# A change to a kernel

A Trainium2 kernel in Tile. Each change is traced through the code before it is run; then its result is given, and at the end why.

## The inputs

From the reference program:

~~~python
D_MODEL = 2048
BATCH = 1
SEQ = 256
DEPTH = 1
ATTN_HEADS = 8
HEAD_DIM = 128
ATTN_WIDTH = ATTN_HEADS * HEAD_DIM
CONV_WIDTH = D_MODEL // 2
CONV_K = 3
MOBA_BLOCK = 256
MOBA_TOP_K = 3
QUERY_CHUNK = 64
D_FF = 4 * D_MODEL
PLE_DIM = 256
RMS_EPS = 1e-6
IN_SIZES = (ATTN_WIDTH, ATTN_WIDTH, ATTN_WIDTH, CONV_WIDTH, CONV_WIDTH, CONV_WIDTH, D_MODEL, D_MODEL)
IN_COLS = sum(IN_SIZES)
kernel_name = 'hybrid_moba_shortconv_block'
_drawn_inputs = setup_inputs
def setup_inputs(seed: int = 0) -> dict:
    key = jax.random.key(seed)
    ks = jax.random.split(key, 16)
    f32 = jnp.float32
    def nrm(k, shape, scale):
        return jax.random.normal(k, shape, f32) * scale
    def gain(k, shape):
        return 1.0 + 0.05 * jax.random.normal(k, shape, f32)
    return {
        'x': nrm(ks[0], (BATCH, SEQ, D_MODEL), 1.0),
        'p': nrm(ks[1], (DEPTH, BATCH, SEQ, PLE_DIM), 1.0),
        'g_mix': gain(ks[2], (DEPTH, D_MODEL)),
        'w_in': nrm(ks[3], (DEPTH, D_MODEL, IN_COLS), D_MODEL ** -0.5),
        'g_q': gain(ks[4], (DEPTH, HEAD_DIM)),
        'g_k': gain(ks[5], (DEPTH, HEAD_DIM)),
        'w_conv': nrm(ks[6], (DEPTH, CONV_K, CONV_WIDTH), CONV_K ** -0.5),
        'w_attn_out': nrm(ks[7], (DEPTH, ATTN_WIDTH, D_MODEL), ATTN_WIDTH ** -0.5),
        'w_conv_out': nrm(ks[8], (DEPTH, CONV_WIDTH, D_MODEL), CONV_WIDTH ** -0.5),
        'w_o': nrm(ks[9], (DEPTH, D_MODEL, D_MODEL), D_MODEL ** -0.5),
        'g_mlp': gain(ks[10], (DEPTH, D_MODEL)),
        'w_up': nrm(ks[11], (DEPTH, D_MODEL, D_FF), D_MODEL ** -0.5),
        'w_down': nrm(ks[12], (DEPTH, D_FF, D_MODEL), D_FF ** -0.5),
        'g_ple': gain(ks[13], (DEPTH, D_MODEL)),
        'w_ple_gate': nrm(ks[14], (DEPTH, D_MODEL, D_MODEL), D_MODEL ** -0.5),
        'w_ple_proj': nrm(ks[15], (DEPTH, PLE_DIM, D_MODEL), PLE_DIM ** -0.5),
    }
def setup_inputs(seed=0):
    import zlib
    import numpy as np
    out = dict(_drawn_inputs(seed))
    spreads = {}
    factors = {'g_q': 8.0, 'g_k': 8.0, 'g_ple': 23.076}
    for name, (base, spread) in spreads.items():
        noise = np.random.default_rng([zlib.crc32(name.encode()), seed]).standard_normal(out[name].shape)
        drawn = base * np.exp(spread * noise) if base else spread * noise
        out[name] = __import__('jax').numpy.asarray(drawn.astype(out[name].dtype))
    for name, factor in factors.items():
        out[name] = (out[name] * factor).astype(out[name].dtype)
    return out
~~~

## The kernel

This version passes the check below.

~~~python
from contextlib import ExitStack
import concourse.bass as bass
import concourse.tile as tile
from concourse import mybir
from concourse.masks import make_causal_mask, make_identity
from concourse._compat import with_exitstack
F32 = mybir.dt.float32
F32R = mybir.dt.float32r
BF16 = mybir.dt.bfloat16
AF = mybir.ActivationFunctionType
ALU = mybir.AluOpType
AX = mybir.AxisListType
PSUM = bass.MemoryType.PSUM
N_SLOT = 44
N_PART = 8
P = 128
S = 256
D = 2048
NT = S // P
HEADS = 8
HD = 128
CW = 512
KU = 4
UNIT = 2048
HALF = UNIT // 2
EPS = 1e-6
SCALE = HD ** -0.5
MASKED = -3.0e38
G_MIX, G_MLP, G_PLE, G_Q, G_K, W_CONV = 0, 16, 32, 48, 49, 50
N_VEC = W_CONV + 24
@with_exitstack
def hybrid_block_kernel(ctx: ExitStack, tc: tile.TileContext, ins: dict, out: bass.AP):
    nc = tc.nc
    const = ctx.enter_context(tc.tile_pool(name="const", bufs=1))
    wp = ctx.enter_context(tc.tile_pool(name="wp", bufs=N_PART))
    bp = ctx.enter_context(tc.tile_pool(name="bp", bufs=N_SLOT))
    sm = ctx.enter_context(tc.tile_pool(name="sm", bufs=2))
    pp = ctx.enter_context(tc.tile_pool(name="pp", bufs=1, space=PSUM))
    dram = ctx.enter_context(tc.tile_pool(name="dram", bufs=1, space=bass.MemoryType.DRAM))
    def slot(shape, dtype, name):
        return bp.tile(shape, dtype, tag="slot", name=name)
    banks = {"acc": [0, 1, 2, 3, 4, 5], "tr": [6, 7]}
    def psum(kind, shape, name):
        i = banks[kind].pop(0)
        banks[kind].append(i)
        return pp.tile(shape, F32, tag=f"b{i}", name=name)
    def bank(name):
        return psum("acc", [P, CW], name)
    ordered = [False]
    last_split = {}
    def behind(ins):
        prev = last_split[ins.ins.engine]
        order = mybir.DependencyInfo(mybir.DependencyClass.NoSync, mybir.DependencyReason.DATA)
        tc.add_manual_dep(ins.ins, prev, order, reason="behind")
    def inorder(ins):
        return tc.keep_in_program_order(ins) if ordered[0] else ins
    def act(*args, **kw):
        return inorder(nc.scalar.activation(*args, **kw))
    def mm(*args, **kw):
        return inorder(nc.tensor.matmul(*args, **kw))
    ordered_loads = [True]
    def load(*args):
        dma = nc.sync.dma_start(*args)
        return tc.keep_in_program_order(dma) if ordered[0] or ordered_loads[0] else dma
    class vec_ops:
        def __getattr__(self, name):
            return lambda *args, **kw: inorder(getattr(nc.vector, name)(*args, **kw))
    dve = vec_ops()
    vec = const.tile([P, N_VEC], F32, name="vec")
    nc.scalar.dma_start(vec, ins["vec"])
    zero = const.tile([P, CW], BF16, name="zero")
    dve.memset(zero, 0.0)
    idle = psum("tr", [P, CW], "idle")
    for _ in range(9):
        mm(idle, zero[:, :P], zero, start=True, stop=True)
    half = const.tile([P, 8], F32, name="half")
    dve.memset(half, -0.5)
    warm = const.tile([P, 8], F32, name="warm")
    act(warm, half, AF.Copy)
    ident = const.tile([P, P], F32, name="ident")
    make_identity(nc, ident)
    ones = const.tile([P, P], F32, name="ones")
    nc.gpsimd.memset(ones, 1.0)
    mask = slot([P, 3, P], F32, "mask")
    make_causal_mask(nc, mask[:, 0, :], MASKED)
    nc.gpsimd.memset(mask[:, 1, :], 0.0)
    make_causal_mask(nc, mask[:, 2, :], MASKED)
    def col(i):
        return vec[:, i:i + 1]
    def rsqrt_mean(dst, sumsq, n, k):
        dve.tensor_scalar(dst, sumsq, 1.0 / n, EPS, op0=ALU.mult, op1=ALU.add)
        nc.gpsimd.tensor_tensor(dst, dst, half[:, :k], op=ALU.pow)
    def high(hi, src):
        act(hi, src, AF.Copy)
    def low(lo, src, hi):
        dve.tensor_sub(lo, src, hi.bitcast(F32))
    def split(hi, lo, src, gain=None):
        if gain is None:
            pair = act(hi, src, AF.Copy), dve.tensor_sub(lo, src, hi.bitcast(F32))
            last_split.update((i.ins.engine, i.ins.name) for i in pair)
        else:
            act(hi, src, AF.Copy, scale=gain)
            dve.scalar_tensor_tensor(lo, src, gain, hi.bitcast(F32), op0=ALU.mult, op1=ALU.subtract)
    def xsplit(xs, k, src, gain=None, room=None):
        x = slot([P, 2, S], F32R, "x") if room is None else room
        split(x[:, 0, :], x[:, 1, :], src, gain)
        xs[k] = x
    pending = []
    def run_pending(n):
        for _ in range(min(n, len(pending))):
            pending.pop(0)()
    def split_half(raw, step=HALF, between=None):
        hi = wp.tile([P, HALF], F32R, tag="hi", name="w_hi")
        lo = wp.tile([P, HALF], F32R, tag="lo", name="w_lo")
        for i in range(0, HALF, step):
            if between:
                between(i // step)
            split(hi[:, i:i + step], lo[:, i:i + step], raw[:, i:i + step])
        return hi, lo
    def load_unit(w):
        raw = wp.tile([P, UNIT], F32, tag="raw", name="raw", bufs=4)
        load(raw, w)
        return [split_half(raw[:, h * HALF:(h + 1) * HALF]) for h in range(2)]
    def load_half(w):
        raw = wp.tile([P, HALF], F32, tag="raw", name="raw", bufs=4)
        load(raw, w)
        return split_half(raw)
    def load_rows(w):
        raw = wp.tile([P, UNIT], F32, tag="raw", name="raw", bufs=4)
        load(raw.rearrange("p (n f) -> p n f", n=4), w.rearrange("n p f -> p n f"))
        src = raw.rearrange("p (n k m) -> p k n m", n=4, k=KU)
        halves = []
        for h in range(2):
            hi = wp.tile([P, HALF], F32R, tag="hi", name="w_hi")
            lo = wp.tile([P, HALF], F32R, tag="lo", name="w_lo")
            view = [t.rearrange("p (k n m) -> p k n m", n=4, k=2) for t in (hi, lo)]
            for j in range(2):
                split(view[0][:, j], view[1][:, j], src[:, 2 * h + j])
            halves.append((hi, lo))
        return halves
    def rows(units, xs, name, pops=1):
        nu = len(units)
        ps = [bank(f"ps_{name}_{t}") for t in range(NT)]
        for u, unit in enumerate(units):
            wt = unit()
            for j in range(KU):
                k = KU * u + j
                hi, lo = (p[:, (j % 2) * CW:(j % 2 + 1) * CW] for p in wt[j // 2])
                for t in range(NT):
                    xh, xl = (xs[k][:, i, t * P:(t + 1) * P] for i in range(2))
                    mm(ps[t], xh, hi, start=k == 0, stop=False)
                    mm(ps[t], xh, lo, start=False, stop=False)
                    mm(ps[t], xl, hi, start=False, stop=k == KU * nu - 1)
            run_pending(pops)
        return ps
    def qkv(c, loader=load_unit):
        return [lambda u=u: loader(ins["w_qkv"][c, u]) for u in range(4)]
    def tiles(wname, n, us=range(4)):
        w = ins[wname]
        return [lambda u=u: load_rows(w[n:n + 4, :, u * CW:(u + 1) * CW]) for u in us]
    def tile_of(wt, part, i):
        return wt[i // 8][part][:, (i % 8) * P:(i % 8 + 1) * P]
    def cols(wt, xs, name, at=0, nk=16, flush=None, ps=None):
        ps = bank(f"ps_{name}") if ps is None else ps
        def high(k):
            mm(ps, tile_of(wt, 0, at + k), xs[k].rearrange("p a s -> p (a s)"), start=k == 0, stop=k == nk - 1)
        for k in range(nk - 1):
            if k == flush:
                run_pending(len(pending))
            high(k)
        for k in range(nk):
            mm(ps[:, S:], tile_of(wt, 1, at + k), xs[k][:, 0, :], start=False, stop=False)
        high(nk - 1)
        return ps
    def summed(wt, xs, name, at=0, nk=16):
        ps = bank(f"ps_{name}")
        for k in range(nk):
            for part, i in ((0, 0), (0, 1), (1, 0)):
                mm(ps[:, :S], tile_of(wt, part, at + k), xs[k][:, i, :], start=(k, part, i) == (0, 0, 0), stop=k == nk - 1 and part == 1)
        return ps
    def total(dst, ps):
        act(dst, ps[:, S:], AF.Copy)
        dve.tensor_add(dst, ps[:, :S], dst)
    def temp(name):
        return sm.tile([P, S], F32, tag="temp", name=name, bufs=10)
    def square_sum(ss, i, src):
        if i == 0:
            act(ss, src, AF.Square)
        else:
            sq = slot([P, 2, S], F32, "sq")
            act(sq, src, AF.Square)
            dve.tensor_add(ss, ss, sq)
    def rstd_columns(ss, name, n=2):
        ps = psum("tr", [P, NT], f"ps_ss_{name}")
        for t in range(NT):
            for i in range(n):
                mm(ps[:, t:t + 1], ss[:, i, t * P:(t + 1) * P], ones[:, 0:1], start=i == 0, stop=i == n - 1)
        rstd = const.tile([P, NT], F32, name=f"rstd_{name}")
        rsqrt_mean(rstd, ps, D, NT)
        return rstd
    def one_part(ss):
        dve.tensor_add(ss[:, 0, :], ss[:, 0, :], ss[:, 1, :])
    def rstd_diag(rstd, name):
        diag = slot([P, NT, P], F32, f"diag_{name}")
        for t in range(NT):
            dve.tensor_scalar_mul(diag[:, t, :], ident, rstd[:, t:t + 1])
        return diag
    def rstd_rows(diag, name, tag="rstd_row"):
        ps = psum("tr", [P, S], f"ps_rstd_{name}")
        mm(ps, ones, diag.rearrange("p t s -> p (t s)"), start=True, stop=True)
        row = const.tile([P, S], F32, tag=tag, name=f"rstd_row_{name}")
        act(row, ps, AF.Copy)
        return row
    xT, st0, xraw = {}, {}, {}
    ss0 = slot([P, 2, S], F32, "ss0")
    def load_x(u, k=None):
        if u not in xraw:
            xraw[u] = slot([P, 2, S], F32, f"x_{u}")
        src = ins["xT"][u].rearrange("p (k s) -> p k s", s=S)
        if k is None:
            load(xraw[u], src)
        else:
            load(xraw[u][:, k, :], src[:, k, :])
    def first_chunks(chunks, names):
        ps = [[bank(f"ps_{name}_{t}") for t in range(NT)] for name in names]
        wt, raw = {}, {}
        ordered[0] = True
        def load_w(k, c):
            raw[k, c] = slot([P, CW], F32, "raw_first")
            load(raw[k, c], ins["w_qkv"][chunks[c], k // KU][:, k % KU * CW:(k % KU + 1) * CW])
        def product(c, k):
            hi, lo = (p[:, k % 2 * CW:(k % 2 + 1) * CW] for p in wt[c, k // 2])
            for i, w in ((0, hi), (0, lo), (1, hi)):
                for t in range(NT):
                    mm(ps[c][t], xT[k][:, i, t * P:(t + 1) * P], w, start=k == 0 and (i, w) == (0, hi), stop=k == 15 and i == 1)
        def parts(c, k):
            if k % 2 == 0:
                wt[c, k // 2] = tuple(wp.tile([P, HALF], F32R, tag=n, name=f"w_{n}") for n in ("hi", "lo"))
            return [p[:, k % 2 * CW:(k % 2 + 1) * CW] for p in wt[c, k // 2]]
        def load_k(k):
            if k == 0:
                load_w(0, 0)
                load_x(0, 0)
                load_w(0, 1)
                load_w(0, 2)
                load_x(0, 1)
            elif k < 16:
                for c in range(3):
                    load_w(k, c)
                if k % 2 == 1 and k < 15:
                    load_x(k // 2 + 1)
        for k in range(4):
            load_k(k)
        for k in range(16):
            load_k(k + 4)
            src, gain = xraw[k // 2][:, k % 2, :], col(G_MIX + k)
            x = xT[k] = slot([P, 2, S], F32R, "x")
            w = [parts(c, k) for c in range(3)]
            if k < 4:
                high(w[0][0], raw[k, 0])
                dve.tensor_scalar(x[:, 0, :], src, gain, None, op0=ALU.mult)
                low(w[0][1], raw[k, 0], w[0][0])
                dve.scalar_tensor_tensor(x[:, 1, :], src, gain, x[:, 0, :].bitcast(F32), op0=ALU.mult, op1=ALU.subtract)
            else:
                split(x[:, 0, :], x[:, 1, :], src, gain)
            for c in range(k < 4, 3):
                split(w[c][0], w[c][1], raw[k, c])
            if k % 2 == 1:
                square_sum(ss0, k // 2, xraw[k // 2])
            if k == 12:
                st0["gains"] = rstd_diag(vec[:, G_Q:G_Q + 2], "gains")
            if k < 12:
                for c in range(3):
                    product(c, k)
        for c in range(3):
            for k in range(12, 16):
                product(c, k)
            if c == 0:
                st0["col"] = rstd_columns(ss0, "mix")
                gains = rstd_rows(st0["gains"], "gains", "gains")
                st0["gains"] = gains.rearrange("p (i d) -> p i d", d=HD)
        ordered[0] = False
        return ps
    qs, ks, vs = {}, {}, {}
    def tokens(ps, name):
        parts = []
        for t in range(NT):
            raw = slot([P, CW], F32, f"{name}_{t}")
            act(raw, ps[t], AF.Copy, scale=st0["col"][:, t:t + 1])
            parts.append(raw)
        return parts
    def qk_evac(ps, name):
        parts = tokens(ps, name)
        ssq = sm.tile([P, NT, 4], F32, tag="ssqh", name=f"ssq_{name}")
        for t in range(NT):
            junk = sm.tile([P, HD], F32, tag="junk", name="junk", bufs=1)
            for h in range(4):
                act(junk, parts[t][:, h * HD:(h + 1) * HD], AF.Square, accum_out=ssq[:, t, h:h + 1])
        rinv = sm.tile([P, NT, 4, 1], F32, tag="rinvh", name=f"rinv_{name}")
        rsqrt_mean(rinv.rearrange("p t h o -> p (t h o)"), ssq.rearrange("p t h -> p (t h)"), HD, NT * 4)
        for t in range(NT):
            for h in range(4):
                x = parts[t][:, h * HD:(h + 1) * HD]
                dve.scalar_tensor_tensor(x, x, rinv[:, t, h, :], st0["gains"][:, name[0] == "k", :], op0=ALU.mult, op1=ALU.mult)
        rows_out = turned_room(f"turned_{name}")
        for t in range(NT):
            turn_out(rows_out[t * P:(t + 1) * P, :], parts[t])
        return rows_out
    def turn_out(dst, src, room=None):
        blocks = slot(src.shape, F32, "blocks") if room is None else room
        dve.transpose(blocks, src)
        nc.gpsimd.dma_start(dst, blocks if len(dst.shape) == 2 else blocks.rearrange("t (h c) -> t h c", c=S))
    def turn_in(dst, src):
        blocks = src.rearrange("(a i) (n b j) -> b i n a j", i=32, b=4, j=32)
        for b in range(4):
            nc.gpsimd.dma_start(dst[b * 32:(b + 1) * 32].rearrange("i n (a j) -> i n a j", j=32), blocks[b])
    def turned_room(name, tokens=S, columns=CW):
        return dram.tile([tokens, columns], F32, name=name)
    attnT, heads = {}, {}
    def head(h):
        c = h // 4
        o = (h % 4) * HD
        st = {}
        def fetch():
            st["qk"] = slot([P, 2, S], F32, f"qkT_{h}")
            for i, src in enumerate((qs[c], ks[c])):
                turn_in(st["qk"][:, i:i + 1, :], src[:, o:o + HD])
        def scores():
            if h % 4 < 3:
                heads[h + 1][0]()
            qk = st["qk"]
            ps = psum("tr", [P, 3, P], f"ps_s_{h}")
            mm(ps[:, 0, :], qk[:, 0, :P], qk[:, 1, :P], start=True, stop=True)
            mm(ps[:, 1:3, :], qk[:, 0, P:], qk[:, 1, :], start=True, stop=True)
            s = slot([P, 3, P], F32, f"s_{h}")
            dve.scalar_tensor_tensor(s, ps, SCALE, mask, op0=ALU.mult, op1=ALU.add)
            nmax = sm.tile([P, NT], F32, tag="nmax", name=f"nmax_{h}")
            den = sm.tile([P, NT], F32, tag="den", name=f"den_{h}")
            for t, part in enumerate((s[:, 0, :], s[:, 1:3, :].rearrange("p a b -> p (a b)"))):
                dve.tensor_reduce(nmax[:, t:t + 1], part, axis=AX.X, op=ALU.max, negate=True)
                act(part, part, AF.Exp, bias=nmax[:, t:t + 1], accum_out=den[:, t:t + 1])
            dve.reciprocal(den, den)
            dve.tensor_scalar_mul(s[:, 0, :], s[:, 0, :], den[:, 0:1])
            dve.tensor_scalar_mul(s[:, 1:3, :], s[:, 1:3, :], den[:, 1:2])
            out = turned_room(f"turned_p_{h}", P, 3 * P)
            turn_out(out, s.rearrange("p a b -> p (a b)"))
            st["pT"] = slot([P, 3, P], F32, f"pT_{h}")
            turn_in(st["pT"], out)
        def values():
            pT = st["pT"]
            ps = psum("tr", [P, S], f"ps_o_{h}")
            mm(ps, vs[c][0][:, o:o + HD], pT[:, 0:2, :], start=True, stop=False)
            mm(ps[:, P:], vs[c][1][:, o:o + HD], pT[:, 2, :], start=False, stop=True)
            xsplit(attnT, h, ps)
        heads[h] = fetch, scores, values
    for c in range(2):
        if c == 0:
            ps_q, ps_k, ps_v = first_chunks((0, 2, 4), ("q0", "k0", "v0"))
            qs[c], ks[c] = qk_evac(ps_q, "q0"), qk_evac(ps_k, "k0")
            vs[c] = tokens(ps_v, "v0")
        else:
            ps_q = rows(qkv(1), xT, "q1")
            ordered_loads[0] = False
            qs[c] = qk_evac(ps_q, "q1")
            ks[c] = qk_evac(rows(qkv(3), xT, "k1"), "k1")
            vs[c] = tokens(rows(qkv(5), xT, "v1"), "v1")
        for h in range(4 * c, 4 * c + 4):
            head(h)
        heads[4 * c][0]()
        none = lambda: None
        if c == 0:
            pending.extend((none,) * 6 + (heads[0][1], none, none, none, heads[0][2], heads[1][1]))
            pending.extend((heads[2][1], none, none, heads[3][1], heads[1][2], none))
        else:
            for h in range(4, 8):
                pending.extend((heads[h][1], heads[h - 2][2], none))
            pending.extend((heads[6][2], lambda: conv(0), lambda: conv(1), heads[7][2], lambda: conv(2), lambda: conv(3)))
    convT, turned_c = {}, {}
    def conv(j):
        u, cb = (t[:, j % 2, :] for t in turned_c[j // 2])
        y = temp("y")
        behind(act(y, u, AF.Copy, scale=col(W_CONV + 16 + j)))
        for d, w in ((1, 8), (2, 0)):
            behind(dve.scalar_tensor_tensor(y[:, d:], u[:, :S - d], col(W_CONV + w + j), y[:, d:], op0=ALU.mult, op1=ALU.add))
        behind(dve.tensor_mul(y, y, cb))
        xsplit(convT, j, y)
    def turned_tiles(parts, name, room=None):
        out = dram.tile([2, S, S], F32, name=f"turned_{name}")
        for t in range(NT):
            turn_out(out[:, t * P:(t + 1) * P, :].rearrange("h t c -> t h c"), parts[t])
        halves = []
        for i in range(2):
            halves.append(slot([P, 2, S], F32, f"{name}_{i}") if room is None else room[:, 2 * i:2 * i + 2, :])
            turn_in(halves[i], out[i])
        return halves
    for q in range(2):
        u = tokens(rows(tiles("w_in", 8 + 4 * q), xT, f"cc_{q}"), f"u_{q}")
        ps = rows(tiles("w_in", 16 + 4 * q), xT, f"cx_{q}")
        for t in range(NT):
            dve.scalar_tensor_tensor(u[t], ps[t], st0["col"][:, t:t + 1], u[t], op0=ALU.mult, op1=ALU.mult)
        u = turned_tiles(u, f"uT_{q}", wp.tile([P, 4, S], F32, tag="t", name="uT", bufs=2))
        cb = tokens(rows(tiles("w_in", 4 * q), xT, f"cb_{q}"), f"cb_{q}")
        for i, pair in enumerate(zip(u, turned_tiles(cb, f"cbT_{q}"))):
            turned_c[2 * q + i] = pair
    pending.extend([none] * 10)
    for j in range(4, 8):
        pending.extend((lambda j=j: conv(j), none))
    def transposed(n, src, done):
        ps = psum("tr", [P, 2, S], f"tr_{n}")
        for i in range(2):
            o = (n + i) % 4 * P
            for t in range(NT):
                nc.tensor.transpose(ps[:, i, t * P:(t + 1) * P], src[t][:, o:o + P], ident)
        done(n, ps)
    mT, m_raw = {}, {}
    def split_m(n, src):
        room = wp.tile([P, 2, 2, S], F32R, tag="t", name="x_m", bufs=2) if n < 4 else None
        for i in range(2):
            xsplit(mT, n + i, src[i], room=None if room is None else room[:, i])
    def fetch_m(n, src):
        m_raw[n] = [temp(f"m_{n + i}") for i in range(2)]
        for i in range(2):
            o = (n + i) % 4 * P
            turn_in(m_raw[n][i].unsqueeze(1), src[:, o:o + P])
    for c in range(4):
        gates = []
        for i in range(2):
            ps = rows(tiles("w_in", 24 + 16 * i + 4 * c), xT, f"g{i}_{c}", pops=2)
            g = [slot([P, CW], F32, f"g{i}_{c}_{t}") for t in range(NT)]
            for t in range(NT):
                act(g[t], ps[t], AF.Sigmoid, scale=st0["col"][:, t:t + 1])
            gates.append(g)
        run_pending(len(pending))
        for i, xs in enumerate((attnT, convT)):
            ps = rows(tiles("w_branch", 4 * c, range(2 * i, 2 * i + 2)), xs, f"y{i}_{c}")
            for t in range(NT):
                dve.tensor_mul(gates[i][t], ps[t], gates[i][t])
        for t in range(NT):
            dve.tensor_add(gates[0][t], gates[0][t], gates[1][t])
        if c < 3:
            rows_out = turned_room(f"turned_m_{c}")
            for t in range(NT):
                turn_out(rows_out[t * P:(t + 1) * P, :], gates[0][t], gates[1][t])
            for n in (4 * c, 4 * c + 2):
                fetch_m(n, rows_out)
                pending.extend([lambda: None] * 3 + [lambda n=n: split_m(n, m_raw[n])])
        else:
            for n in (4 * c, 4 * c + 2):
                pending.append(lambda n=n, m=gates[0]: transposed(n, m, lambda n, ps: split_m(n, [ps[:, i, :] for i in range(2)])))
    r = {}
    def add_to_r(n, src):
        dst = r[n // 2][:, n % 2, :]
        for i in range(2):
            dve.tensor_add(dst, src[:, i * S:(i + 1) * S], dst)
    for u in range(8):
        r[u] = slot([P, 2, S], F32, f"r_{u}")
        load(r[u], ins["xT"][u].rearrange("p (k s) -> p k s", s=S))
    hT = {}
    ss1 = slot([P, 2, S], F32, "ss1")
    r_kept = [dram.tile([P, 2, S], F32, tag=f"r{u}", name=f"r_kept_{u}") for u in range(8)]
    for n in range(16):
        add_to_r(n, cols(load_unit(ins["w_o"][n]), mT, f"o_{n}", flush=12))
        xsplit(hT, n, r[n // 2][:, n % 2, :], col(G_MLP + n))
        if n % 2 == 1:
            square_sum(ss1, n // 2, r[n // 2])
            if n == 15:
                one_part(ss1)
            nc.gpsimd.dma_start(r_kept[n // 2], r[n // 2])
    LEAD = 6
    N_GROUP, GROUP = 6, 4
    N_BOTH = N_GROUP * GROUP
    hP = {}
    uT, u_raw, wS, sums, wU, evac = {}, {}, {}, {}, {}, {}
    banks["acc"], banks["tr"] = [4, 5, 6], [2, 3]
    prod = {}
    units = [("up", i) for i in range(64)] + [("dn", (3, n)) for n in range(8, 16)]
    NU = len(units)
    units += [("pg", (n, n + 1, h)) for h in (1, 0) for n in range(0, LEAD, 2)]
    gates = {}
    items = []
    for i in range(N_GROUP):
        for side in ((0, 1), (1, 0))[i % 2]:
            items += [(side, j) for j in range(GROUP * i, GROUP * (i + 1))]
    items += [(0, j) for j in range(N_BOTH, 32)]
    first_of, last_of, seen, run = set(), set(), set(), []
    for a, b in zip([None] + items, items):
        if a is None or a[0] != b[0]:
            first_of.add(b)
            if a:
                last_of.add(a)
    FIRST = 5
    HALVED = {(0, 0), (0, 9)}
    staged = {g: [] for g in range(-2, NU + 4)}
    g = FIRST
    for a in items:
        assert g >= 2 * a[1] + 3
        for xs in ((0, 1), (2, 3)) if a in HALVED or a[1] >= N_BOTH else ((0, 1, 2, 3),):
            staged[g] = [(a, x) for x in xs]
            g += 1
    assert g == NU - 1
    def gate_part(n, wt, ks, first):
        ps = gates[n]
        def high_part(k):
            mm(ps, wt[0][:, k % 8 * P:(k % 8 + 1) * P], hP[k].rearrange("p a s -> p (a s)"), start=first and k == ks[0], stop=not first and k == ks[-1])
        last = 2 if first else 1
        for k in ks[:-last]:
            high_part(k)
        for k in ks:
            mm(ps[:, S:], wt[1][:, k % 8 * P:(k % 8 + 1) * P], hP[k][:, 0, :], start=False, stop=False)
        for k in ks[-last:]:
            high_part(k)
    def load_raw(g):
        if g < len(units) and g not in wU:
            kind, i = units[g]
            wU[g] = [wp.tile([P, UNIT], F32, tag="raw", name="raw", bufs=4)]
            if kind == "pg":
                for k, n in enumerate(i[:2]):
                    load(wU[g][0][:, k * HALF:(k + 1) * HALF], ins["w_ple_gate"][n][:, i[2] * HALF:(i[2] + 1) * HALF])
            else:
                load(wU[g][0], ins["w_up"][i] if kind == "up" else ins["w_down"][16 * i[0] + i[1]])
    def half_tiles(name):
        return tuple(wp.tile([P, HALF], F32R, tag=t, name=f"{name}_{t}") for t in ("hi", "lo"))
    def unit_half(g, h):
        if g >= len(units):
            return (lambda: None,) * 2
        raw = wU[g][0][:, h * HALF:(h + 1) * HALF]
        hi, lo = half_tiles("w")
        wU[g].append((hi, lo))
        return lambda: high(hi, raw), lambda: low(lo, raw, hi)
    ADDED = set(items[4::2])
    def pair_part(a, n, d):
        side, j = a
        n += 16 * (j // 8) + 8 * side
        k = 2 * (j % 8) + d
        return ins["w_down"][n:n + 4, :, k * P:(k + 1) * P].rearrange("n p m -> p n m")
    BLOCKS = ((0, 0), (4, 1), (4, 0), (0, 1))
    def load_pair(a):
        raw = wp.tile([P, 4, CW], F32, tag="raw", name="raw_s", bufs=4)
        wS[a]["raw"] = raw
        for i, block in enumerate(BLOCKS):
            if i != 2 or a not in ADDED:
                load(raw[:, i, :].rearrange("p (n m) -> p n m", n=4), pair_part(a, *block))
        if a in ADDED:
            nc.gpsimd.dma_start(wS[a]["t13"], raw[:, 0:2, :], accum_op=ALU.add)
    def load_added(a):
        wS[a] = {}
        if a in ADDED:
            t = wS[a]["t13"] = wp.tile([P, 2, CW], F32, tag="t", name="t13", bufs=2)
            for i in range(2):
                load(t[:, i, :].rearrange("p (n m) -> p n m", n=4), pair_part(a, *BLOCKS[2]))
    def sum_u(j):
        a11, a12, a21, a22 = (u_raw[2 * j + k][:, t * P:(t + 1) * P] for t in range(2) for k in range(2))
        s = slot([P, 4, P], F32, "s_raw")
        dve.tensor_sub(s[:, 0, :], a21, a22)
        dve.tensor_sub(s[:, 1, :], s[:, 0, :], a11)
        dve.tensor_sub(s[:, 2, :], a11, a21)
        dve.tensor_add(s[:, 3, :], a12, s[:, 1, :])
        return s
    def evacuated(ps, name, scale=None):
        st = slot([P, CW], F32, name)
        if scale is None:
            act(st, ps, AF.Copy)
        else:
            act(st, ps, AF.Copy, scale=scale)
        return st
    def keep(w, names, hi, lo):
        for i, name in enumerate(names):
            w[name] = hi[:, i * CW:(i + 1) * CW], lo[:, i * CW:(i + 1) * CW]
    def make(a, xs, evacuate, work):
        w, j = wS[a], a[1]
        raw = w["raw"]
        flat, halves = "p a f -> p (a f)", "p (a f) -> p a f"
        fresh = None
        if 0 in xs:
            if j not in sums:
                fresh = sum_u(j)
                sums[j] = tuple(slot([P, 4, P], F32R, f"s_{i}") for i in range(2))
            sh, sl = sums[j]
            for i in range(4):
                w[f"S{i + 1}"] = sh[:, i, :], sl[:, i, :]
            hi, lo = half_tiles("b")
            keep(w, ("B11", "B22"), hi, lo)
            src = raw[:, 0:2, :].rearrange(flat)
            high(hi, src)
            evacuate()
            if fresh is not None:
                high(sh, fresh)
            low(lo, src, hi)
            if a in ADDED:
                t13 = w["t13"]
            else:
                t13 = raw[:, 0:3:2, :]
                dve.tensor_add(t13, raw[:, 0:2, :], raw[:, 2:3, :].to_broadcast([P, 2, CW]))
            w["raw13"] = t13
        if 2 in xs:
            b21 = w["B21"] = tuple(slot([P, CW], F32R, f"b21_{n}") for n in range(2))
            high(b21[0], raw[:, 3, :])
            evacuate()
            fill()
            dve.tensor_add(raw[:, 1, :], raw[:, 1, :], w["raw13"][:, 0, :])
            if 0 in xs:
                low(b21[1], raw[:, 3, :], b21[0])
                dve.tensor_add(raw[:, 3, :], raw[:, 1, :], raw[:, 3, :])
                raw24 = raw[:, 1:4:2, :]
            else:
                dve.tensor_add(raw[:, 2, :], raw[:, 1, :], raw[:, 3, :])
                low(b21[1], raw[:, 3, :], b21[0])
                raw24 = raw[:, 1:3, :]
                work()
        if 0 in xs:
            if fresh is not None:
                low(sl, fresh, sh)
            if 2 not in xs:
                work()
            t13 = half_tiles("t13")
            keep(w, ("T1", "T3"), *t13)
            view = [t.rearrange(halves, a=2) for t in t13]
            high(view[0], w["raw13"])
            fill()
            low(view[1], w["raw13"], view[0])
        if 2 in xs:
            t24 = half_tiles("t24")
            keep(w, ("T2", "T4"), *t24)
            view = [t.rearrange(halves, a=2) for t in t24]
            high(view[0], raw24)
            fill()
            low(view[1], raw24, view[0])
    PRODUCTS = ((("P1", "A11", "B11", 0, 3), ("P3", "S4", "B22", 0, 3)),
                (("P5", "S1", "T1", 0, 3), ("P7", "S3", "T3", 0, 2)),
                (("P7", "S3", "T3", 2, 3), ("P2", "A12", "B21", 0, 3)),
                (("P6", "S2", "T2", 0, 3), ("P4", "A22", "T4", 0, 3)))
    NAMES = ("P1", "P3", "P5", "P7", "P2", "P6", "P4")
    def products(a, x):
        j = a[1]
        for name, left, b, n0, n1 in PRODUCTS[x]:
            if a in first_of and n0 == 0:
                prod[name] = pp.tile([P, CW], F32, tag=f"b{int(name[1]) - 1}", name=name)
            if left[0] == "A":
                at = slice((int(left[1]) - 1) * P, int(left[1]) * P)
                k = 2 * j + int(left[2]) - 1
                xs = [uT[k][:, h, at] if k in uT else first_half(k)[:, h, :] for h in range(2)]
            else:
                xs = wS[a][left]
            for n in range(n0, n1):
                mm(prod[name], xs[n == 2], wS[a][b][n == 1], start=a in first_of and n == 0, stop=(a in last_of or a == items[-1]) and n == 2)
    parts = {(side, name): dram.tile([P, CW], F32, tag=f"part_{side}_{name}", name=f"part_{side}_{name}") for side in range(2) for name in NAMES}
    stored = set()
    def store(side, name):
        st = evacuated(prod[name], "part")
        how = {"accum_op": ALU.add} if (side, name) in stored else {}
        stored.add((side, name))
        nc.gpsimd.dma_start(parts[side, name], st, **how)
    def scaled(dst, src, by, other, how=ALU.add):
        dve.scalar_tensor_tensor(dst, src, by, other, op0=ALU.mult, op1=how)
    jobs, turns_due = [], []
    def fetch_part(side, h):
        tiles = {}
        for names in (("P2", "P4"), ("P3", "P5"), ("P1", "z"), ("P7", "P6")):
            t = slot([P, 2, S], F32, "part_in")
            for i, name in enumerate(names):
                tiles[name] = t[:, i, :]
                if name != "z":
                    load(tiles[name], parts[side, name][:, h * S:(h + 1) * S])
        p1, p2, p3, p4, p5, p6, p7, z = (tiles[n] for n in ("P1", "P2", "P3", "P4", "P5", "P6", "P7", "z"))
        def first():
            act(z, p1, AF.Copy, scale=up0)
            act(p1, p1, AF.Copy, scale=up1)
        jobs.extend((
            first,
            lambda: scaled(p7, p7, up1, p1),
            lambda: scaled(p2, p2, up0, z),
            lambda: scaled(p7, p6, up1, p7),
            lambda: scaled(z, p5, up0, z, ALU.subtract),
            lambda: scaled(p4, p4, up1, p7),
            lambda: (scaled(p3, p3, up0, z), turns_due.append((4 * side + h, (p2, p4)))),
            lambda: scaled(p5, p5, up1, p7, ALU.subtract),
            lambda: (scaled(p3, p6, down0, p3), turns_due.append((4 * side + 2 + h, (p3, p5)))),
        ))
    def turn_part(u, src):
        ps = bank("ps_part").rearrange("p (i s) -> p i s", i=2)
        for i in range(2):
            for t in range(NT):
                inorder(nc.tensor.transpose(ps[:, i, t * P:(t + 1) * P], src[t][:, i * P:(i + 1) * P], ident))
        def out():
            st = slot([P, 2, S], F32, "part_out")
            act(st, ps, AF.Copy)
            nc.gpsimd.dma_start(r_kept[u], st, accum_op=ALU.add)
        filling.append(out)
    filling = []
    def fill(n=1):
        for _ in range(min(n, len(filling))):
            filling.pop(0)()
    firsts = {}
    def first_half(k):
        return firsts[k // 4][:, k % 4 // 2]
    def up_sum(k, st):
        a = u_raw[k] = temp("a")
        dve.tensor_add(a, st[:, :S], st[:, S:])
    def up_parts(k):
        if k in uT:
            return uT[k], u_raw[k]
        return first_half(k), u_raw[k][:, :P]
    def up_high(k):
        act(u_raw[k], u_raw[k], AF.Relu)
        fill()
        act(u_raw[k], u_raw[k], AF.Square)
        fill()
        if k % 2 or k >= 2 * N_BOTH:
            uT[k] = slot([P, 2, S], F32R, "x")
        elif k % 4 == 0:
            firsts[k // 4] = slot([P, 2, 2, P], F32R, "x_first")
        x, src = up_parts(k)
        high(x[:, 0, :], src)
    def up_low(k):
        x, src = up_parts(k)
        low(x[:, 1, :], src, x[:, 0, :])
    def enter_high(n):
        hP[n] = slot([P, 2, S], F32R, "x")
        act(hP[n][:, 0, :], r[n // 2][:, n % 2, :], AF.Copy, scale=col(G_PLE + n))
    def enter_low(n):
        x = hP[n]
        dve.scalar_tensor_tensor(x[:, 1, :], r[n // 2][:, n % 2, :], col(G_PLE + n), x[:, 0, :].bitcast(F32), op0=ALU.mult, op1=ALU.subtract)
    squares = {}
    def square(u):
        squares[u] = slot([P, 2, S], F32, "sq") if squares else ss2
        act(squares[u], r[u], AF.Square)
    def add_square(u):
        if squares[u] is not ss2:
            dve.tensor_add(ss2, ss2, squares[u])
    def dn_done(q, n, st):
        y = temp("y_dn")
        dve.tensor_add(y, st[:, :S], st[:, S:])
        dve.tensor_mul(y, y, row1)
        to = r[n // 2][:, n % 2, :]
        if n < 12:
            nc.gpsimd.dma_start(to, y, accum_op=ALU.add)
        else:
            dve.tensor_add(to, to, y)
    def load_r(u):
        r[u] = slot([P, 2, S], F32, f"r_{u}")
        nc.gpsimd.dma_start(r[u], r_kept[u])
    fetching = {NU - 18: (1, 0), NU - 16: (1, 1), NU - 14: (0, 0), NU - 12: (0, 1)}
    for g in range(2):
        load_raw(g)
        for h in range(2):
            for work in unit_half(g, h):
                work()
    load_raw(2)
    made = 1
    ended = None
    for g in range(NU):
        kind, i = units[g]
        ordered[0] = g > 1
        if g in (5, 7):
            banks["acc"] = [7, 5] if g == 5 else [7]
        reach = 1 if FIRST <= g < NU - 8 else 2
        for n in range(g + 2, g + reach + 2):
            load_raw(n)
        for a, x in staged[g + 1]:
            if x == 0:
                load_pair(a)
        for a, x in staged[g + 2]:
            if x == 0:
                load_added(a)
        if g in fetching:
            fetch_part(*fetching[g])
        for u in {NU - 8: (4, 5, 6, 7), NU - 4: (0, 1), NU - 3: (2, 3)}.get(g, ()):
            load_r(u)
        if g == NU - 3:
            ss2 = slot([P, 2, S], F32, "ss2")
        if g == NU - 2:
            praw = slot([P, 2, S], F32, "p")
            load(praw, ins["pT"].rearrange("p (k s) -> p k s", s=S))
        xs = hT if kind == "up" else {k: uT[16 * i[0] + k] for k in range(16)}
        ps = cols(wU[g][1:], xs, f"{kind}_{g}")
        ending = any(a in last_of for a, _ in staged[g - 1])
        carried = len(filling)
        if ending:
            assert not filling
            for a, x in staged[g - 1]:
                products(a, x)
        if g == 0:
            rstd1 = rstd_columns(ss1, "mlp", 1)
            scales = const.tile([P, 2 * NT], F32, name="scales")
            dve.tensor_mul(scales[:, :NT], rstd1, rstd1)
            dve.tensor_scalar_mul(scales[:, NT:], scales[:, :NT], -1.0)
            up0, up1, down0, down1 = (scales[:, t:t + 1] for t in range(2 * NT))
        if g == 1:
            row1 = rstd_rows(rstd_diag(scales, "mlp"), "mlp")
        done = [n for n in range(g) if n in evac] if g > 1 else []
        ups = [units[n][1] for n in done if units[n][0] == "up"]
        for k in ups:
            up_sum(k, evac.pop(done.pop(0)))
        halves = []
        while made < g + reach:
            made += 1
            load_raw(made)
            halves += [(made, 0), (made, 1)]
        for h in halves:
            on_act, on_dve = unit_half(*h)
            on_act()
            fill()
            on_dve()
        for k in ups:
            up_high(k)
        for k in ups:
            up_low(k)
        for n in done:
            dn_done(*units[n][1], evac.pop(n))
        taken = []
        queue = [] if ending else list(staged[g - 1])
        def take():
            if taken:
                return
            taken.append(evacuated(ps, kind))
            if ending:
                side = staged[g - 1][0][0][0]
                filling.extend(lambda name=name: store(side, name) for name in NAMES)
            if due and queue:
                products(*queue.pop(0))
                turn_part(*due.pop(0))
        due = [turns_due.pop(0)] if turns_due else []
        def run_jobs():
            for _ in range(min(4, len(jobs))):
                jobs.pop(0)()
        fill(carried)
        if staged[g]:
            make(staged[g][0][0], [x for _, x in staged[g]], take, run_jobs)
        take()
        if g == NU - 1:
            p1 = [evacuated(prod["P1"], "p1", by) for by in (up0, up1)]
            d, e = (slot([P, CW], F32, n) for n in "de")
            scaled(d, prod["P5"], up0, p1[0], ALU.subtract)
            scaled(e, prod["P3"], up0, d)
        entering = {NU - 2: (8, 9), NU - 1: (10, 11, 12, 13, 14)}.get(g, ())
        for n in entering:
            enter_high(n)
            if n % 2 == 1:
                square(n // 2)
        for n in entering:
            enter_low(n)
        evac[g] = taken[0]
        if kind == "up" and i == 63:
            up_sum(i, evac.pop(g))
            up_high(i)
            up_low(i)
        for a, x in queue:
            products(a, x)
        assert not due
    assert not jobs and not turns_due
    half_of = {(n, h): (NU + n // 2 + (1 - h) * LEAD // 2, n % 2) for n in range(LEAD) for h in range(2)}
    def half_gate(n, h):
        g, i = half_of[n, h]
        if h == 1:
            gates[n] = bank(f"ps_pg_{n}")
        gate_part(n, wU[g][1 + i], range(8 * h, 8 * h + 8), h == 1)
    def prepare(n, h):
        g, i = half_of[n, h]
        if i == 0 and g not in wU:
            load_raw(g)
        return unit_half(g, i)
    def split_gate(n, h):
        for work in prepare(n, h):
            work()
    turned = {}
    def turn(n, m):
        transposed(n, m, lambda n, ps: turned.update({n // 2: ps}))
    def end_r(u):
        dve.tensor_add(r[u], turned[u], r[u])
        for n in (2 * u, 2 * u + 1):
            enter_high(n)
        square(u)
    def enter(u):
        for n in (2 * u, 2 * u + 1):
            enter_low(n)
    load_raw(NU + 3)
    banks["acc"], banks["tr"] = [7, 5, 1, 3, 4, 2], [0, 6]
    f, c11, u3, c12, c21, c22 = (slot([P, CW], F32, n) for n in ("f", "c11", "u3", "c12", "c21", "c22"))
    scaled(f, prod["P7"], up1, p1[1])
    scaled(c11, prod["P2"], up0, p1[0])
    scaled(u3, prod["P6"], up1, f)
    scaled(c21, prod["P4"], up1, u3)
    dn_done(3, 15, evac.pop(NU - 1))
    enter_high(15)
    square(7)
    enter_low(15)
    scaled(c12, prod["P6"], down0, e)
    scaled(c22, prod["P5"], up1, u3, ALU.subtract)
    half_gate(0, 1)
    low_part = {}
    def gate_high(n, h):
        do, low_part[n, h] = prepare(n, h)
        do()
    gate_high(4, 1)
    turns = ((0, (c11, c21)), (2, (c11, c21)), (4, (c12, c22)), (6, (c12, c22)))
    weights = ((4, 1), (5, 1), (0, 0), (1, 0), (2, 0))
    for u in range(4):
        turn(*turns[u])
        end_r(u)
        gate_high(*weights[u + 1])
        low_part[weights[u]]()
        enter(u)
        add_square((5, 6, 7, 0)[u])
        half_gate(u + 1, 1)
    half_gate(5, 1)
    for u in (1, 2, 3):
        add_square(u)
    one_part(ss2)
    low_part[2, 0]()
    pT = {}
    for k in range(2):
        xsplit(pT, k, praw[:, k, :])
    for n in range(2):
        half_gate(n, 0)
        if n == 0:
            rstd2 = rstd_columns(ss2, "ple", 1)
            split_gate(3, 0)
    ordered[0] = False
    def finish(n, gate, proj):
        y = temp(f"o_{n}")
        if n < 15:
            total(y, gate)
            dve.tensor_mul(y, y, row2)
        else:
            dve.tensor_mul(y, gate[:, :S], row2)
        act(y, y, AF.Sigmoid)
        if n < 15:
            z = temp(f"proj_{n}")
            if n < 4:
                dve.tensor_add(z, proj[:, :S], proj[:, S:])
            else:
                total(z, proj)
        else:
            z = proj[:, :S]
        dve.tensor_mul(y, z, y)
        dve.tensor_add(y, y, r[n // 2][:, n % 2, :])
        load(out[n * P:(n + 1) * P, :], y)
    ready, projs = [], {}
    for n in range(16):
        if n == 0:
            wproj = load_half(ins["w_ple_proj"][0])
            for m in range(4):
                projs[m] = evacuated(cols([wproj], pT, f"proj_{m}", at=2 * m, nk=2, ps=psum("tr", [P, CW], f"ps_proj_{m}")), "proj")
        elif n % 4 == 0:
            wproj = load_half(ins["w_ple_proj"][n // 4])
        if n < LEAD:
            if n >= 2:
                if n >= 4:
                    split_gate(n, 0)
                half_gate(n, 0)
            gate = gates[n]
        else:
            gate = (cols if n < 15 else summed)(load_unit(ins["w_ple_gate"][n]), hP, f"pg_{n}")
        if n < 4:
            proj = projs[n]
        else:
            proj = (cols if n < 15 else summed)([wproj], pT, f"proj_{n}", at=2 * (n % 4), nk=2)
        ready.append((n, gate, proj))
        if n == 0:
            continue
        if n == 1:
            row2 = rstd_rows(rstd_diag(rstd2, "ple"), "ple")
        for args in ready:
            finish(*args)
        ready = []
def _chunks(w):
    import numpy as _np
    k, n = w.shape
    w = w.reshape(k // (KU * P), KU, P, n // CW, CW).transpose(3, 0, 2, 1, 4)
    return _np.ascontiguousarray(w).reshape(n // CW, k // (KU * P), P, UNIT)
def _tiles(w):
    import numpy as _np
    k, n = w.shape
    w = w.reshape(k // D, 16, P, n // P, P).transpose(0, 3, 2, 1, 4)
    return _np.ascontiguousarray(w).reshape(-1, P, UNIT)
def kernel(**inputs):
    import numpy as _np
    import concourse.bacc as _bacc
    from concourse.bass_utils import run_bass_kernel_spmd as _run
    a = {k: _np.asarray(v) for k, v in inputs.items()}
    def pairs(v):
        t = v.T.reshape(-1, 2, P, S).transpose(0, 2, 1, 3)
        return _np.ascontiguousarray(t).reshape(-1, P, 2 * S)
    lay = {"xT": pairs(a["x"][0]), "pT": pairs(a["p"][0, 0])[0]}
    rows = [a[k][0].reshape(-1, P) for k in ("g_mix", "g_mlp", "g_ple", "g_q", "g_k", "w_conv")]
    lay["vec"] = _np.ascontiguousarray(_np.concatenate(rows, axis=0).T)
    w_in = a["w_in"][0]
    lay["w_qkv"] = _chunks(w_in[:, :3 * HEADS * HD])
    lay["w_in"] = _tiles(w_in[:, 3 * HEADS * HD:])
    lay["w_branch"] = _tiles(_np.concatenate([a["w_attn_out"][0], a["w_conv_out"][0]], axis=0))
    for k in ("w_o", "w_up", "w_down", "w_ple_gate"):
        lay[k] = _tiles(a[k][0])
    w = a["w_ple_proj"][0].reshape(2, P, 4, 4, P).transpose(2, 1, 3, 0, 4)
    lay["w_ple_proj"] = _np.ascontiguousarray(w).reshape(4, P, HALF)
    nc = _bacc.Bacc("TRN2", target_bir_lowering=False, num_devices=1)
    ins = {
        k: nc.dram_tensor(f"in_{k}_dram", v.shape, mybir.dt.from_np(v.dtype), kind="ExternalInput").ap()
        for k, v in lay.items()
    }
    out = nc.dram_tensor("out_dram", (D, S), F32, kind="ExternalOutput").ap()
    with tile.TileContext(nc) as tc:
        hybrid_block_kernel(tc, ins, out)
    r = _run(nc, [{f"in_{k}_dram": v for k, v in lay.items()}], core_ids=[0])
    return _np.ascontiguousarray(r.results[0]["out_dram"].T).reshape(1, S, D)
~~~

## The check

Each version is built for the chip and then run in the instruction-level simulator with its race detector on. The run must end, and the outputs must be finite and agree with the reference within bounds. A version can fail by a data race, a semaphore race, a deadlock, NaN or inf, wrong values, a read of memory that it has not written, or a refusal by the build. The simulator fills memory that was never written with NaN and refuses most reads of bytes that still belong to an earlier tile. Tile gives a tile its slot at its first write; tiles of one tag take their slots in the order in which the code first writes them, while other ready work may be reordered; a deadlock over slots is found when the kernel is built. The race detector takes semaphore waits and drains, with what follows from them, as order. Queue order serves between TensorE's matmuls and transposes, except in the row-tile case below; on another engine it does not order a compute instruction's write after an earlier compute instruction's read, whatever the distance. It also counts as data races, when nothing orders them, two engines on one PSUM bank and 32-partition quadrant, reads included; two matmuls from different row tiles of one tiling mode into one bank and quadrant; and two Pool instructions in which different Q7 cores both read or both write the same 16 partitions, the cores being counted from each operand's start partition. A wait on an engine's compute instruction covers its earlier compute instructions. Most reads of SBUF or PSUM bytes last written under another tensor's name are refused, padding included.

## Change 1, to the kernel above

~~~diff
--- before.py
+++ after.py
@@ -527,7 +527,9 @@
         hi, lo = half_tiles("w")
         wU[g].append((hi, lo))
         return lambda: high(hi, raw), lambda: low(lo, raw, hi)
-    ADDED = set(items[4::2])
+    LAST = len(items) - 8
+    NATIVE = set(items[LAST:])
+    ADDED = {items[n] for n in range(GROUP, LAST) if (n - GROUP) % (2 * GROUP) in (0, 4, 6)} | set(items[LAST:])
     def pair_part(a, n, d):
         side, j = a
         n += 16 * (j // 8) + 8 * side
@@ -552,9 +554,9 @@
         a11, a12, a21, a22 = (u_raw[2 * j + k][:, t * P:(t + 1) * P] for t in range(2) for k in range(2))
         s = slot([P, 4, P], F32, "s_raw")
         dve.tensor_sub(s[:, 0, :], a21, a22)
-        dve.tensor_sub(s[:, 1, :], s[:, 0, :], a11)
-        dve.tensor_sub(s[:, 2, :], a11, a21)
-        dve.tensor_add(s[:, 3, :], a12, s[:, 1, :])
+        dve.tensor_sub(s[:, 2, :], s[:, 0, :], a11)
+        dve.tensor_sub(s[:, 1, :], a11, a21)
+        dve.tensor_add(s[:, 3, :], a12, s[:, 2, :])
         return s
     def evacuated(ps, name, scale=None):
         st = slot([P, CW], F32, name)
@@ -576,8 +578,11 @@
                 fresh = sum_u(j)
                 sums[j] = tuple(slot([P, 4, P], F32R, f"s_{i}") for i in range(2))
             sh, sl = sums[j]
-            for i in range(4):
-                w[f"S{i + 1}"] = sh[:, i, :], sl[:, i, :]
+            for i, name in enumerate(("S1", "S3", "S2", "S4")):
+                w[name] = sh[:, i, :], sl[:, i, :]
+            if a in NATIVE:
+                w["S1"], w["S3"] = fresh[:, 0, :], fresh[:, 1, :]
+                fresh, sh, sl = (t[:, 2:, :] for t in (fresh, sh, sl))
             hi, lo = half_tiles("b")
             keep(w, ("B11", "B22"), hi, lo)
             src = raw[:, 0:2, :].rearrange(flat)
@@ -596,6 +601,7 @@
             b21 = w["B21"] = tuple(slot([P, CW], F32R, f"b21_{n}") for n in range(2))
             high(b21[0], raw[:, 3, :])
             evacuate()
+            out_turned()
             fill()
             dve.tensor_add(raw[:, 1, :], raw[:, 1, :], w["raw13"][:, 0, :])
             if 0 in xs:
@@ -612,12 +618,17 @@
                 low(sl, fresh, sh)
             if 2 not in xs:
                 work()
-            t13 = half_tiles("t13")
-            keep(w, ("T1", "T3"), *t13)
-            view = [t.rearrange(halves, a=2) for t in t13]
-            high(view[0], w["raw13"])
-            fill()
-            low(view[1], w["raw13"], view[0])
+            out_turned()
+            if a in NATIVE:
+                w["T1"], w["T3"] = w["raw13"][:, 0, :], w["raw13"][:, 1, :]
+                fill()
+            else:
+                t13 = half_tiles("t13")
+                keep(w, ("T1", "T3"), *t13)
+                view = [t.rearrange(halves, a=2) for t in t13]
+                high(view[0], w["raw13"])
+                fill()
+                low(view[1], w["raw13"], view[0])
         if 2 in xs:
             t24 = half_tiles("t24")
             keep(w, ("T2", "T4"), *t24)
@@ -641,6 +652,10 @@
                 xs = [uT[k][:, h, at] if k in uT else first_half(k)[:, h, :] for h in range(2)]
             else:
                 xs = wS[a][left]
+            if a in NATIVE and b in ("T1", "T3"):
+                if n0 == 0:
+                    mm(prod[name], xs, wS[a][b], start=a in first_of, stop=a in last_of or a == items[-1])
+                continue
             for n in range(n0, n1):
                 mm(prod[name], xs[n == 2], wS[a][b][n == 1], start=a in first_of and n == 0, stop=(a in last_of or a == items[-1]) and n == 2)
     parts = {(side, name): dram.tile([P, CW], F32, tag=f"part_{side}_{name}", name=f"part_{side}_{name}") for side in range(2) for name in NAMES}
@@ -685,8 +700,11 @@
             st = slot([P, 2, S], F32, "part_out")
             act(st, ps, AF.Copy)
             nc.gpsimd.dma_start(r_kept[u], st, accum_op=ALU.add)
-        filling.append(out)
-    filling = []
+        turned_out.append(out)
+    filling, turned_out = [], []
+    def out_turned():
+        while turned_out:
+            turned_out.pop(0)()
     def fill(n=1):
         for _ in range(min(n, len(filling))):
             filling.pop(0)()
@@ -739,7 +757,7 @@
     def load_r(u):
         r[u] = slot([P, 2, S], F32, f"r_{u}")
         nc.gpsimd.dma_start(r[u], r_kept[u])
-    fetching = {NU - 18: (1, 0), NU - 16: (1, 1), NU - 14: (0, 0), NU - 12: (0, 1)}
+    fetching = {44: (0, 0), 47: (0, 1), 53: (1, 0), 57: (1, 1)}
     for g in range(2):
         load_raw(g)
         for h in range(2):
@@ -819,14 +837,15 @@
             if due and queue:
                 products(*queue.pop(0))
                 turn_part(*due.pop(0))
-        due = [turns_due.pop(0)] if turns_due else []
+        due = [turns_due.pop(0)] if turns_due and queue else []
         def run_jobs():
-            for _ in range(min(4, len(jobs))):
+            for _ in range(min(3, len(jobs))):
                 jobs.pop(0)()
         fill(carried)
         if staged[g]:
             make(staged[g][0][0], [x for _, x in staged[g]], take, run_jobs)
         take()
+        out_turned()
         if g == NU - 1:
             p1 = [evacuated(prod["P1"], "p1", by) for by in (up0, up1)]
             d, e = (slot([P, CW], F32, n) for n in "de")
~~~

### Trace

1. Hunks in order.
 - `ADDED`/`NATIVE`: items 48 to 55 become native; the pattern of DMA-added items changes (pool tag `t`, 2 buffers).
 - `sum_u`: S2 and S3 swap positions 1 and 2 of `s_raw`.
 - `make`, S names: native items take S1 and S3 from `fresh`; `fresh, sh, sl` shrink to positions 2 and 3.
 - `make`: `out_turned()` in two places; native T1 and T3 come straight from `raw13`.
 - `products`: one F32 matmul for native P5 and P7.
 - `turn_part`: its `out` moves to a new list, `turned_out`.
 - `fetching`: g = 54, 56, 58, 60 becomes 44, 47, 53, 57, with side 0 first.
 - `due` needs a queue; `run_jobs` runs 3 jobs, not 4; one further `out_turned()` follows `take()`.

2. Schedule numbers. There are 56 items, so LAST = 48. Item 0 is staged at g = 5 and 6; items 1 to 16 at n+6; item 17, (0,9), at 23 and 24; items 18 to 47 at n+7, that is 25 to 54. Items 48 to 55 are halved and fill 55 to 70. That meets `assert g == NU - 1` with NU = 72.

3. S names. `s[:,1]` = a11-a21 is S3, `s[:,2]` = S1-a11 is S2, and `s[:,3]` = a12+S2 is S4. The list ("S1","S3","S2","S4") matches these positions. Native items are (0,24) to (0,31), each j new, so `fresh` is never None there. `sh[:, 0:2]` stays unwritten, and for native items nobody reads it, because `w["S1"]` and `w["S3"]` are replaced.

4. Native matmul. Stationary `fresh[:,0,:]` is [128,128] F32 and moving `t13[:,0,:]` is [128,512] F32, both in SBUF; the output is one 2 KiB bank. The head scores already multiply F32 by F32. For x = 2, P7 has n0 = 2 and `continue`s, so T3 is added once. `t13` is only read after its DMA add: `raw[:,1,:]` is the target of the later addition, not `raw13`. These lines are sound.

5. Tag `t`. A native item staged at G loads at G-2 and is last read by the products at G+1. Two items on, the load is at G+2. Earlier added items stand at least 2 trips apart (8, 10, 12, 16...). Two buffers suffice.

6. `turned_out`. A `turn_part` runs inside `take()`. In a full item the call after `evacuate()` drains the list; in a first half the call after `work()` does; otherwise the one after `take()` does. Nothing is left over. `due` is popped only with a queue, so `assert not due` holds.

7. Fetch times: is side 0 complete at g = 44? Its last stored item is (0,19), n = 35, staged at 42, so `ending` is true at g = 43. There `take()` extends `filling` with 7 stores, and the full item of g = 43 calls `fill()` three times: P1, P3, P5. At g = 44 `fetch_part(0,0)` stands before any `fill`. P7, P2, P6 and P4 are therefore loaded before their third accumulating DMA is traced. Tile orders that store after the load, so the loads take old sums: four K pairs are missing from those products. This is a value fault if the kernel builds.

8. When are the jobs consumed? `make` calls `work()` in two places: `if 2 not in xs`, and the `else` of `if 0 in xs`. A full item, with xs = (0,1,2,3), reaches neither. Items at g = 44 to 54 are all full, so no job runs before g = 55. The four `part_in` tiles of each fetch are read by jobs, so they stay held: 4 from g = 44, 8 from 47, 12 from 53.

9. Does tag `slot`, with `N_SLOT = 44`, hold that? Live at g = 53, late in `make` for (0,22), before `products` of (0,21):
 - `hT`: 16, read by `cols` for up units until g = 63.
 - `part_in`: 12.
 - odd `uT` 43, 45, 47: 3.
 - `firsts[10]`, `firsts[11]`: 2.
 - `uT` 48 to 52 (k ≥ 48 takes a full slot each, and `dn` reads them): 5.
 - `sums` of j = 21, 22, 23: 6.
 - `b21` of (0,21) and (0,22): 4.
 - `evac[53]`: 1.
 The total is 49 against 44.

10. Cross-check at g = 50, at `low(sl, fresh, sh)` for (1,23): 16 + 8 `part_in` + 4 odd + 2 firsts + 2 (48, 49) + 8 sums + 1 `s_raw` + 4 `b21` + 1 evac = 46, also over 44. Without the 8 parts it is 38. As a check of the method on the kernel before, g = 63: 16 hT + 16 uT + 1 `s_raw` + 2 sums + 2 `b21` + about 2 evac + 4 parts + 1 `part_out` = about 44, which fits the constant.

11. Can reordering free a slot? The held `part_in` tiles are released only by jobs at g = 55 and after, and by the turns that these jobs put into `turns_due`. With `ordered[0]` true, ACT, DVE and TensorE work keeps program order, so those jobs stand behind the `sums` and `b21` writes that want slots. First writes of one tag also follow code order. The cycle closes: the g = 50 writes wait for slots freed by g ≥ 55 jobs, which wait behind the g = 50 writes.

12. Remaining place: at 3 jobs a trip from g = 55, 36 jobs last to g = 66. (1,0) hands over `turns_due` at 63 and (1,1) at 66, while `load_r` for u = 4 to 7 stands at g = 64. Those loads would miss the accumulations into `r_kept`: a second value fault.

13. Weighing. Steps 7 and 12 would give wrong numbers, but only in a kernel that builds. The slot shortage of steps 9 to 11 depends on code order alone, is over by 2 at g = 50 and 5 at g = 53, and is met during the build. The forecast is a deadlock over the `slot` tag, with wrong values behind it should the count be off.

Verdict before the run: it deadlocks (chance of passing: 4 in 100).

### Result

The version deadlocked.

~~~text
DeadlockException: Deadlock detected!
Tile raw_s_10707 (needed by I-10708, InstDMACopy from kernel.py::63) is waiting for a slot of tag 'raw' of pool 'wp' (bufs=4); all of that tag's slots are held by raw_10600, raw_10705, raw_s_10496, raw_s_10602.
Tile part_10694 (needed by I-10695, InstActivation from kernel.py::58) is waiting for a slot of tag 'slot' of pool 'bp' (bufs=44); all of that tag's slots are held by b21_0_10682, b21_1_10683, part_in_10172, part_in_10175, part_in_10178, part_in_10180, part_in_9845, part_in_9848, part_in_9851, part_in_9853, s_0_10235, s_0_10340, s_0_10449, s_0_10554, s_1_10236, s_1_10341, s_1_10450, s_1_10555, up_10679, x_10117, x_10332, x_10441, x_10546, x_10673, x_4789, x_4837, x_4887, x_4935, x_4987, x_5035, x_5087, x_5135, x_5187, x_5235, x_5287, x_5335, x_5387, x_5435, x_5487, x_5535, x_9680, x_9913, x_fi [cut]
Tile P3_10797 (needed by I-10798, InstMatmult from kernel.py::60) is waiting for a slot of tag 'b2' of pool 'pp' (bufs=1); all of that tag's slots are held by P3_9941.
If the tiles on a line above must be live at the same time, raise bufs= for their tag or give some of them another tag.
  line 1020, in kernel: with tile.TileContext(nc) as tc:
~~~

## Trying a fix

Steps 8 and 11 found it: eight `part_in` tiles, 9845 to 9853 and 10172 to 10180, hold `slot` while store tile `part_10694` waits; the holder list is cut. The `fetching` line needs times near the jobs, side 1 first, which answers steps 7 and 12.

~~~diff
--- before.py
+++ after.py
@@ -758,5 +758,5 @@
         r[u] = slot([P, 2, S], F32, f"r_{u}")
         nc.gpsimd.dma_start(r[u], r_kept[u])
-    fetching = {44: (0, 0), 47: (0, 1), 53: (1, 0), 57: (1, 1)}
+    fetching = {54: (1, 0), 57: (1, 1), 60: (0, 0), 63: (0, 1)}
     for g in range(2):
         load_raw(g)
~~~

Three jobs a trip finish each fetch at g = 57, 60, 63 and 66. Side 1 turns end at 62, before `load_r` at 64; side 0 turns fall at 64, 65, 67 and 68, before their loads at 68 and 69. All stores precede their fetches. The highest `slot` count found is 43 of 44, at the head of g = 63; a missed tile there, or an untested fault in the native products, is the risk. Chance of passing: 86 in 100.

The patched version passed the check.

The run confirms that the later `fetching` times end the deadlock and give right values; the patched version was not run on a chip. It cures the fault. The count of 43 was not tested, and the native products passed only with the other hunks, so none is proven alone. The try credits step 11 too much: that step put the stop at the writes of g = 50, while the message puts it at a store of g = 51. Given up are the fetches at 44, 47 and 53 and side 0 first. Running `work()` in full items too was untried, and would leave step 7's early read.

## Why change 1 failed

The live tiles of one tag may not exceed its `bufs`, and ordered work cannot step past a write on its own engine that waits for a slot. The rule comes from the message and from `keep_in_program_order` in the code. Before the change these lines were protected because the first fetch stood at g = 54, one trip before the halved items begin to run jobs and after the last `ending` trip.

On a chip. The build stops while the instructions are being ordered, so no program exists and nothing reaches a chip.

The trace in hindsight. The forecast of a deadlock was right, and steps 8 and 9 reached the cause: `part_in` held until g = 55.

Step 10, "46, also over 44", is false: TensorE can finish the products of (1,22) before that DVE write, freeing two `b21`, so 44 fit. The message confirms that g = 50's sums, `s_0_10554` and `s_1_10555`, were placed. Step 11, "the g = 50 writes wait", and step 13, "over by 2 at g = 50", fall with it: the stop is a `part` store of g = 51. The 49 of g = 53 was never reached, and it has the same flaw: TensorE could finish the products of (0,21) before the late writes of that trip, so step 13's "5 at g = 53" is not forced either.

Step 10's check on the kernel before is false too: `uT[63]` is written from the evacuated sum of g = 63, after the last matmuls that read `hT`, so 16 `hT` and 16 `uT` are never live together. Step 6 places one drain wrongly: in a second half, with xs = (2, 3), the `out_turned()` after `evacuate()` empties the list, not the one after `take()`. Its conclusion that nothing is left over holds.

Step 7, "four K pairs", is false: that run is items 28 to 35, eight pairs. Its "third accumulating DMA" is the third store but only the second that accumulates, since `store` passes no `accum_op` the first time. The early read of step 7 and that of step 12 were never run; the patched version has neither, fetching side 0 from g = 60 and ending side 1's turns at 62, before `load_r` at 64.

To carry over. When a prefetch is moved earlier, find the first trip at which its consumer actually runs, and count the tag's live tiles at every trip between, including stores that must drain a PSUM bank before the next group can start.
